# A change to a kernel

A Trainium2 kernel in raw Bass for eight cores. Each change is traced through the code before it is run; then its result is given, and at the end why.

## The inputs

From the reference program:

~~~python
D_MODEL = 1024
BATCH = 8
SEQ = 2048
DEPTH = 1
HEAD_DIM = 64
N_HEADS_A = 8
N_KV_A = 2
N_HEADS_B = 8
N_KV_B = 2
WIDTH_A = N_HEADS_A * HEAD_DIM
WIDTH_B = N_HEADS_B * HEAD_DIM
MIX_WIDTH = WIDTH_A + WIDTH_B
KV_A = N_KV_A * HEAD_DIM
KV_B = N_KV_B * HEAD_DIM
SPLIT_SIZES = (WIDTH_A, KV_A, KV_A, WIDTH_A, WIDTH_B, KV_B, KV_B, WIDTH_B)
IN_COLS = sum(SPLIT_SIZES)
Q_BLOCK = 128
WINDOW = 128
GRID_W = 64
ROPE_THETA = 10000.0
N_BUCKETS = 32
MAX_DISTANCE = 128
EPS = 1e-6
MASK_VALUE = -1e30
def setup_inputs(seed: int = 0) -> dict:
    key = jax.random.key(seed)
    ks = jax.random.split(key, 14)
    f32 = jnp.float32
    x = jax.random.normal(ks[0], (BATCH, SEQ, D_MODEL), f32)
    c = jax.random.normal(ks[1], (BATCH, D_MODEL), f32)
    w_ada = jax.random.normal(ks[2], (DEPTH, D_MODEL, 3 * D_MODEL), f32) * (0.3 * D_MODEL ** -0.5)
    b_ada = jax.random.normal(ks[3], (DEPTH, 3 * D_MODEL), f32) * 0.01
    g_pre = 1.0 + 0.05 * jax.random.normal(ks[4], (DEPTH, D_MODEL), f32)
    g_post = 1.0 + 0.05 * jax.random.normal(ks[5], (DEPTH, D_MODEL), f32)
    w_in = jax.random.normal(ks[6], (DEPTH, D_MODEL, IN_COLS), f32) * D_MODEL ** -0.5
    qn_a = 1.0 + 0.05 * jax.random.normal(ks[7], (DEPTH, HEAD_DIM), f32)
    kn_a = 1.0 + 0.05 * jax.random.normal(ks[8], (DEPTH, HEAD_DIM), f32)
    sink_b = jax.random.normal(ks[9], (DEPTH, N_HEADS_B), f32)
    w_out = jax.random.normal(ks[10], (DEPTH, MIX_WIDTH, D_MODEL), f32) * MIX_WIDTH ** -0.5
    rel_table = jax.random.normal(ks[11], (N_BUCKETS, N_HEADS_B), f32) * 0.5
    return {"x": x, "c": c, "w_ada": w_ada, "b_ada": b_ada, "g_pre": g_pre,
            "g_post": g_post, "w_in": w_in, "qn_a": qn_a, "kn_a": kn_a,
            "sink_b": sink_b, "w_out": w_out, "rel_table": rel_table}
~~~

## The kernel

This version passes the check below. Parts that the changes do not touch are left out, as marked.

~~~python
import contextlib
import numpy as np
import concourse.bass as bass
import concourse.mybir as mybir
from concourse.bass_utils import run_bass_kernel_spmd
F32 = mybir.dt.float32
BF16 = mybir.dt.bfloat16
AF = mybir.ActivationFunctionType
ALU = mybir.AluOpType
AX = mybir.AxisListType
S = 2048
D = 1024
NT = 16
KC = 8
# ... lines 15 to 46 left out
def build_program():
    nc = bass.Bass("TRN2", target_bir_lowering=False)
    def din(name, shape):
        return nc.dram_tensor(name, list(shape), F32, kind="ExternalInput").ap()
# ... lines 51 to 69 left out
    out_d = nc.dram_tensor("out", [S, D], F32, kind="ExternalOutput").ap()
    row_t = nc.dram_tensor("row", [8, 512], F32, kind="Internal")
    scr_t = nc.dram_tensor("scr", [8, 128, 512], F32, kind="Internal")
# ... lines 73 to 78 left out
    with contextlib.ExitStack() as stack:
        TOTAL_WORDS = 52880
        big = stack.enter_context(nc.sbuf_tensor("big", [128, TOTAL_WORDS], F32))
        psum = stack.enter_context(nc.psum_tensor("psum", [128, 8, 512], F32))
        def sem(name):
            return stack.enter_context(nc.semaphore(name))
        off = [0]
        def region(words):
            o = off[0]
            off[0] += words
            return o
        o_hT = region(8192)
        o_G = region(8192)
        o_W = region(6144)
        o_QKA = region(5120)
        o_QB = region(4096)
        o_KB = region(1024)
        o_GG = region(1024)
        o_X = region(1024)
        o_V = region(2112)
# ... lines 99 to 105 stand in the diff
        def bf16v(o, nwords, parts=slice(0, 128)):
            return big[parts, o:o + nwords].bitcast(BF16)
        hT = bf16v(o_hT, 8192).rearrange("p (k t) -> p k t", k=8)
        GT = bf16v(o_G, 8192).rearrange("p (k t) -> p k t", k=8)
# ... lines 110 to 112 left out
        V66 = bf16v(o_V, 2112).rearrange("p (s d) -> p s d", s=64)
# ... lines 114 to 122 left out
        SLOT_WO = (0, 1, 2, 3, 5, 6, 7, 8)
        sm = [o_SM]
        def small(words):
            o = sm[0]
            sm[0] += words
            return o
        cbf = bf16v(small(192), 192)
        ident_bf, sel_q, sel_k = cbf[:, 0:128], cbf[:, 128:256], cbf[:, 256:384]
        c_sb = f32v(small(8), 8)
        e_sb = f32v(small(8), 8)
        cact_f = f32v(small(8), 8)
        cact_bf = bf16v(small(4), 4)
        modT = f32v(small(16), 16)
        a1 = f32v(small(8), 8)
        ss1 = f32v(small(16), 16)
        rstd1 = f32v(small(16), 16)
        ss5 = f32v(small(16), 16)
        rstd5 = f32v(small(16), 16)
        badaT = f32v(small(24), 24)
        gpreT = f32v(small(8), 8)
        gains = f32v(small(4), 4)
        ropec = f32v(small(192), 192)
# ... lines 145 to 155 stand in the diff
        cosT = f32v(o_A, 2048)
        sinT = f32v(o_A + 2048, 2048)
        xn = [bf16v(o_B + i * 512, 512) for i in range(4)] + [bf16v(o_G + 3072 + i * 512, 512) for i in range(4)]
# ... lines 159 to 165 left out
        rel33 = big[0:32, o_BT:o_BT + 8]
        oh = big[0:32, o_BT + 8:o_BT + 520]
        frow = big[0:8, o_BT + 520:o_BT + 1032]
# ... lines 169 to 175 stand in the diff
        P4 = [bf16v(o_B + 3072 + i * 768, 768).rearrange("p (h j) -> p h j", h=4) for i in range(2)]
        PTB = [bf16v(o_B + 4608 + i * 1536, 1536).rearrange("p (b q) -> p b q", b=24) for i in range(2)]
        NXR = 6
# ... lines 179 to 182 left out
        def bank(b, parts=slice(0, 128)):
            return psum[parts, b, :]
# ... lines 185 to 188 left out
        lo, hi = slice(0, 64), slice(64, 128)
        d_c, d_bada, d_gpre, d_gains, d_rope = sem("d_c"), sem("d_bada"), sem("d_gpre"), sem("d_gains"), sem("d_rope")
        d_rel, d_oh, d_madd, d_sink, d_cbf = sem("d_rel"), sem("d_oh"), sem("d_madd"), sem("d_sink"), sem("d_cbf")
        d_row, d_scr, d_bt, d_bgate, d_gpost = sem("d_row"), sem("d_scr"), sem("d_bt"), sem("d_bgate"), sem("d_gpost")
        d_wada = [sem(f"d_wada{i}") for i in range(4)]
        d_wgate = sem("d_wgate")
        d_xt = [sem(f"d_xt{i}") for i in range(NXT)]
        d_x2 = [sem(f"d_x2{i}") for i in range(NXT)]
        d_wk, d_wv = sem("d_wk"), sem("d_wv")
        d_wq = [sem(f"d_wq{i}") for i in range(2)]
        d_slot = [sem(f"d_slot{i}") for i in range(12)]
        d_wo = [sem(f"d_wo{i}") for i in range(8)]
        d_shuf = [sem(f"d_shuf{i}") for i in range(12)]
        d_ptb = [sem(f"d_ptb{i}") for i in range(2)]
        d_xr = [sem(f"d_xr{i}") for i in range(NXR)]
        d_out = [sem(f"d_out{i}") for i in range(3)]
        s_init, s_cexp, s_cact, s_mod, s_a1 = sem("s_init"), sem("s_cexp"), sem("s_cact"), sem("s_mod"), sem("s_a1")
        s_sq1, s_ln1, s_rstd, s_xn, s_T, s_hT = sem("s_sq1"), sem("s_ln1"), sem("s_rstd"), sem("s_xn"), sem("s_T"), sem("s_hT")
        s_rtab, s_brow, s_frow, s_nsink = sem("s_rtab"), sem("s_brow"), sem("s_frow"), sem("s_nsink")
        s_rmm, s_rsq, s_rss, s_rln, s_rrq = sem("s_rmm"), sem("s_rsq"), sem("s_rss"), sem("s_rln"), sem("s_rrq")
        s_rt, s_radd, s_rst = sem("s_rt"), sem("s_radd"), sem("s_rst")
        s_v, s_vev, s_pf, s_pfe = sem("s_v"), sem("s_vev"), sem("s_pf"), sem("s_pfe")
        s_qk, s_exp, s_pv, s_ar, s_apc, s_atr, s_ap = sem("s_qk"), sem("s_exp"), sem("s_pv"), sem("s_ar"), sem("s_apc"), sem("s_atr"), sem("s_ap")
# ... lines 212 to 219 stand in the diff
        def n_rt(r):
            return 11 * (r // 3) + (0, 3, 7)[r % 3]
        pre_jobs = [("kb", 0, 0), ("qb", 0, 0), ("qb", 1, 0), ("qb", 2, 0), ("qb", 3, 0), ("kb", 0, 1), ("kb", 0, 2), ("kb", 0, 3)]
        NP = len(pre_jobs)
        itersA = [(hp, qc, kb) for hp in range(4) for qc in range(4) for kb in range(NT)]
# ... lines 225 to 227 left out
        OB = (4, 5)
        def out_bank(tb):
            return (0, 2, 4)[tb % 3]
        nM = nA // 2
        others = [("gb", 3, 0)]
# ... lines 233 to 238 stand in the diff
            work[m].append(job + (0,))
            work[m + 1].append(job + (1,))
        for G in range(16):
            m0 = 8 * G
            if G == 0:
                place(m0, ("gb", 0, 0))
                place(m0 + 2, ("gb", 1, 0))
            else:
                for k in range(2):
                    if 2 * (G - 1) + k < len(others):
                        place(m0 + 2 * k, others[2 * (G - 1) + k])
            if G == 13:
                work[m0 + 2].append(("g1", 0, 0, 0))
                work[m0 + 3].append(("g2", 0, 0, 0))
            if G == 14:
                work[m0].append(("g1", 1, 0, 0))
                work[m0 + 1].append(("g2", 1, 0, 0))
            place(m0 + 4, ("ga", G // 4, G % 4))
# ... lines 257 to 268 stand in the diff
        def sp_program(e):
            e.dma_start(out=c_sb, in_=cT_d).then_inc(d_c, 16)
            e.dma_start(out=badaT, in_=badaT_d).then_inc(d_bada, 16)
# ... lines 272 to 285 left out
                e.dma_start(out=xt[tb], in_=x_v[tb]).then_inc(d_xt[tb], 16)
            for r in range(12):
                sp_shuffle(e, r, r // 3)
# ... lines 289 to 299 stand in the diff
                    e.dma_start(out=grow, in_=bgate_d).then_inc(d_bgate, 16)
                if n == 14:
                    e.wait_ge(s_f, number[("ga", 3, 0)] + 1)
# ... lines 303 to 307 left out
            for tb in range(NT - 1):
                e.wait_ge(s_yadd, tb + 1)
                e.dma_start(out=out_v[tb], in_=ytile[tb % 3]).then_inc(d_out[tb % 3], 16)
                if tb + NXR < NT:
                    sp_xr(e, tb + NXR)
            for u in range(2):
                e.wait_ge(s_yadd, NT + u)
                e.dma_start(out=out_v[NT - 1][:, u * 512:(u + 1) * 512], in_=ytile[(NT - 1) % 3][:, u * 512:(u + 1) * 512]).then_inc(d_out[(NT - 1) % 3], 16)
            for i in range(3):
                e.wait_ge(d_out[i], 16 * (len(range(i, NT, 3)) + (1 if i == (NT - 1) % 3 else 0)))
        def sp_xr(e, tb):
            e.dma_start(out=xr[tb % NXR], in_=x_v[tb].rearrange("p (k w) -> p k w", k=4)).then_inc(d_xr[tb % NXR], 16)
        def sp_shuffle(e, r, nt):
            tsl = slice(nt * 512, (nt + 1) * 512)
            st = stage[r % 4]
            e.wait_ge(s_rst, r + 1)
# ... lines 324 to 331 left out
        def pool_program(e):
# ... lines 333 to 341 left out
            for tab, a0 in ((cosT, 0), (sinT, 96)):
                e.tensor_tensor(out=tab.rearrange("p (r c) -> p r c", r=32), in0=ropec[:, a0:a0 + 32].unsqueeze(2).broadcast_to([128, 32, 64]),
                                in1=ropec[:, a0 + 32:a0 + 96].unsqueeze(1).broadcast_to([128, 32, 64]), op=ALU.mult).then_inc(s_rtab, 1)
# ... lines 345 to 371 left out
            e.wait_ge(s_rmm, 12)
            e.wait_ge(s_v, 8)
            for i in range(4):
# ... lines 375 to 388 stand in the diff
                    if ch == 4:
                        e.wait_ge(s_g2, 2)
                    e.dma_start(out=woslot[SLOT_WO[ch]], in_=wout_v[:, ch, :]).then_inc(d_wo[ch], 16)
            if n == 4 and hb == 1:
                e.wait_ge(s_f, number[("ga", 0, 3)] + 1)
                e.dma_start(out=wslot[SLOT_GA[3]], in_=wcol_v[8]).then_inc(d_slot[SLOT_GA[3]], 16)
            if n == 11 and hb == 1:
                e.wait_ge(s_f, number[("qb", 3, 3)] + 1)
                e.dma_start(out=wgate, in_=wada_v[4]).then_inc(d_wgate, 16)
            if n == 12 and hb == 1:
                e.wait_ge(s_f, number[("gb", 3, 3)] + 1)
                e.wait_ge(s_g1, 1)
                e.dma_start(out=wgate, in_=wada_v[5]).then_inc(d_wgate, 16)
        def pool_xn(e, nt, tiles, r):
# ... lines 403 to 407 left out
            for i in tiles:
                tb = 4 * nt + i
                e.tensor_scalar(out=xn[4 * (nt % 2) + i], in0=xt[tb % NXT], scalar1=rstd1[:, tb:tb + 1], scalar2=1.0, op0=ALU.mult, op1=ALU.mult).then_inc(s_xn, 1)
        def pool_rope(e, r):
# ... lines 412 to 415 left out
            if r % 3 == 0:
                e.tensor_tensor(out=a[lo, 0, :], in0=a[lo, 0, :], in1=b[lo, 0, :], op=ALU.subtract).then_inc(s_radd, 1)
                e.wait_ge(s_radd, 2 * r + 1)
                e.tensor_tensor(out=a[hi, 0, :], in0=a[hi, 0, :], in1=b[hi, 0, :], op=ALU.add).then_inc(s_radd, 1)
# ... lines 420 to 442 stand in the diff
            e.matmul(bank(6, slice(0, 8)), rel33, oh, start=True, stop=True).then_inc(s_brow, 1)
            e.wait_ge(d_cbf, 16)
            pe_transpose(e, 0, (0, 1, 2, 3))
            e.wait_ge(s_cact, 4)
            for cb in range(4):
                e.wait_ge(d_wada[cb], 16)
                for j in range(4):
                    fc = cb * 4 + j
                    for kc in range(KC):
                        mm = e.matmul(bank(7)[:, fc:fc + 1], wab[cb][:, kc, j * 128:(j + 1) * 128], cact_bf[:, kc:kc + 1],
                                      start=(kc == 0), stop=(kc == KC - 1))
                mm.then_inc(s_mod, 1)
# ... lines 455 to 475 left out
            for i in range(1, len(pre_jobs)):
                pe_pre(e, i)
# ... lines 478 to 510 stand in the diff
                    pe_gate(e, a)
                elif k == "g2":
                    pe_gate_bcast(e, a)
                else:
                    pe_feat(e, k, a, b, part)
        def pe_transpose(e, nt, fills):
            for f in fills:
# ... lines 518 to 520 left out
                for i in range(4):
                    e.wait_ge(s_xn, 4 * nt + i + 1)
                    for k in range(2):
                        kc = 2 * f + k
                        mm = e.transpose(tps[:, k, i * 128:(i + 1) * 128], xn[4 * (nt % 2) + i][:, kc * 128:(kc + 1) * 128], ident_bf)
                mm.then_inc(s_T, 1)
        def pe_rope_proj(e, r, nt):
            ba, bb = rope_banks(r)
            tsl = slice(nt * 512, (nt + 1) * 512)
# ... lines 530 to 538 left out
            else:
                c0 = 128 + 256 * (r % 3 - 1)
                cols = ((ba, c0), (bb, c0 + 128))
            for b, c0 in cols:
                for kc in range(KC):
                    if r % 3 == 0:
                        e.wait_ge(s_hT, 8 * nt + kc + 1)
                    mm = e.matmul(bank(b), Wqkv[:, kc, c0:c0 + 128], hT[:, kc, tsl], start=(kc == 0), stop=(kc == KC - 1))
            mm.then_inc(s_rmm, 1)
        def pe_rope_sum(e, r):
# ... lines 549 to 551 left out
            if r % 3 == 0:
                e.matmul(bank(6), sel_k, sq[r % 2][:, 0, :], start=True, stop=True).then_inc(s_rss, 1)
            else:
                e.matmul(bank(6), sel_q, sq[r % 2][:, 0, :], start=True, stop=False)
                e.matmul(bank(6), sel_q, sq[r % 2][:, 1, :], start=False, stop=True).then_inc(s_rss, 1)
        def pe_v(e, i):
# ... lines 558 to 562 left out
            for half in range(2):
                tb = 2 * i + half
                for kc in range(KC):
                    mm = e.matmul(bank(7)[:, half * 256:(half + 1) * 256], hT[:, kc, tb * 128:(tb + 1) * 128], Wqkv[:, kc, 640:896],
                                  start=(kc == 0), stop=(kc == KC - 1))
            mm.then_inc(s_v, 1)
        def pe_pre(e, i):
# ... lines 570 to 577 left out
            for kc in range(KC):
                mm = e.matmul(bank(i % 2), wslot[slot][:, kc, :], hT[:, kc, nt * 512:(nt + 1) * 512], start=(kc == 0), stop=(kc == KC - 1))
            mm.then_inc(s_pf, 1)
        def pe_a_qk(e, i):
            hp, qc, kb = itersA[i]
            sL, sU = a_banks(i)
            if hp == 0 and qc == 0 and kb % 4 == 0:
                e.wait_ge(d_shuf[3 * (kb // 4)], 64)
            if hp % 2 == 0 and kb == 0:
                e.wait_ge(d_shuf[3 * qc + 1 + hp // 2], 128)
            if i == 0:
                e.wait_ge(s_pfe, NP)
            if i == 1:
                e.wait_ge(s_rt, n_rt(11))
                e.wait_ge(s_rsq, 11)
            if i >= 2:
                e.wait_ge(s_exp, i - 1)
            qsl, ksl = slice(qc * 512, (qc + 1) * 512), slice(kb * 128, (kb + 1) * 128)
            e.matmul(bank(sL), QKA[lo, 4, ksl], QKA[lo, hp, qsl], start=True, stop=True)
            e.matmul(bank(sU), QKA[hi, 4, ksl], QKA[hi, hp, qsl], start=True, stop=True).then_inc(s_qk, 1)
        def pe_a_pv(e, i):
            hp, qc, kb = itersA[i]
            g = i // NT
            pt = PT[i % 4]
            if i == 0:
                e.wait_ge(s_rt, n_rt(12))
                e.wait_ge(s_vev, 8)
            e.wait_ge(s_exp, i + 1)
            for u in range(2):
                if kb == 0 and g >= 1:
                    e.wait_ge(s_apc, 2 * g - 1 + u)
                for t in range(4):
                    mm = e.matmul(bank(OB[u])[:, 66 * t:66 * t + 65], pt[:, u, 128 * t:128 * t + 128], V66[:, 4 * kb + u, 0:65],
                                  start=(kb == 0 and t == 0), stop=(kb == NT - 1 and t == 3))
            mm.then_inc(s_pv, 1)
# ... lines 613 to 619 stand in the diff
            mm.then_inc(s_atr, 1)
        def pe_wait_bank6(e, job):
            k = order6[job]
            if k == 0:
                e.wait_ge(s_rln, 12)
# ... lines 625 to 630 stand in the diff
            elif kind == "g1":
                e.wait_ge(s_gr, 2 * a + 1)
            elif kind == "g2":
                e.wait_ge(s_gg, a + 1)
            else:
                e.wait_ge(s_fev, number[(kind, a, b)] + 1)
        def pe_feat(e, k, j, nt, part):
            if k == "qb":
                slot = SLOT_QB[j]
            elif k == "gb":
                slot = SLOT_GB[j]
                if nt == 0 and part == 0:
                    e.wait_ge(d_slot[slot], 16)
            else:
                slot = SLOT_GA[j]
                if nt == 0 and part == 0:
                    e.wait_ge(d_slot[slot], 32 if j == 3 else 16)
            if part == 0:
                pe_wait_bank6(e, (k, j, nt))
            for kc in range(4 * part, 4 * part + 4):
                mm = e.matmul(bank(6), wslot[slot][:, kc, :], hT[:, kc, nt * 512:(nt + 1) * 512], start=(kc == 0), stop=(kc == KC - 1))
            if part == 1:
                mm.then_inc(s_f, 1)
        def pe_gate(e, n):
            e.wait_ge(d_wgate, 16 * (n + 1))
            pe_wait_bank6(e, ("g1", n, 0))
            for kc in range(KC):
                mm = e.matmul(bank(6, slice(0, 1)), cact_bf[:, kc:kc + 1], wgate[:, kc, :], start=(kc == 0), stop=(kc == KC - 1))
            mm.then_inc(s_g1, 1)
        def pe_gate_bcast(e, n):
            pe_wait_bank6(e, ("g2", n, 0))
            e.wait_ge(s_gr, 2 * n + 2)
            e.matmul(bank(6), ones_f[0:1, :], grow[:, n * 512:(n + 1) * 512], start=True, stop=True).then_inc(s_g2, 1)
        def pe_b_qk(e, n, h):
            j, parts = 2 * (h // 4) + h % 2, (lo, hi)[(h // 2) % 2]
            c0, c1 = keys(n)
            ksl = slice(128 * (n - 1 + c0), 128 * (n - 1 + c1))
            qsl = slice(128 * n, 128 * (n + 1))
            if n == 0 and h == 0:
                e.wait_ge(s_pfe, NP)
                e.wait_ge(s_vev, 8)
            else:
                e.wait_ge(s_ttr, 8 * n + h)
# ... lines 674 to 689 stand in the diff
                e.wait_ge(s_ap, 13 + tb // 4)
            e.wait_ge(s_bo, tb + 1)
            if tb < 2:
# ... lines 693 to 697 left out
            for n in range(2):
                for ch in range(8):
                    mm = e.matmul(bank(b0 + n), GT[:, ch, tb * 128:(tb + 1) * 128], woslot[SLOT_WO[ch]][:, n * 512:(n + 1) * 512],
                                  start=(ch == 0), stop=(ch == 7))
            mm.then_inc(s_y, 1)
# ... lines 703 to 709 stand in the diff
            act_rope_rq(e, 0)
            act_x(e, 1, (0, 1, 2, 3))
            act_rope_sq(e, 2)
# ... lines 713 to 729 left out
            for i in range(len(pre_jobs)):
                act_pre(e, i)
            for m in range(nM + 2):
# ... lines 733 to 740 stand in the diff
            for tb in range(NT):
                b0 = out_bank(tb)
                yps = psum[:, b0:b0 + 2, :]
# ... lines 744 to 746 left out
                e.activation(out=rstd5[:, tb:tb + 1], in_=ss5[:, tb:tb + 1], func=AF.Ln, scale=1.0 / D, bias=4 * EPS).then_inc(s_yln, 1)
                e.wait_ge(s_yln, tb + 1)
                e.activation(out=rstd5[:, tb:tb + 1], in_=rstd5[:, tb:tb + 1], func=AF.Exp, scale=-0.5).then_inc(s_yrstd, 1)
        def act_x(e, nt, tiles):
# ... lines 751 to 756 left out
            if tiles[-1] == 3:
                bsl = slice(4 * nt, 4 * nt + 4)
                e.wait_ge(s_sq1, 4 * nt + 4)
                e.activation(out=rstd1[:, bsl], in_=ss1[:, bsl], func=AF.Ln, scale=1.0 / D, bias=EPS).then_inc(s_ln1, 1)
                e.wait_ge(s_ln1, nt + 1)
                e.activation(out=rstd1[:, bsl], in_=rstd1[:, bsl], func=AF.Exp, scale=-0.5).then_inc(s_rstd, 1)
        def act_rope_sq(e, r):
            ba, bb = rope_banks(r)
            e.wait_ge(s_rmm, r + 1)
            if r >= 2:
                e.wait_ge(s_rss, r - 1)
            if r % 3 == 0:
                e.activation(out=sq[r % 2][:, 0, :], in_=bank(ba), func=AF.Square).then_inc(s_rsq, 1)
            else:
                e.activation(out=sq[r % 2], in_=psum[:, ba:ba + 2, :], func=AF.Square).then_inc(s_rsq, 1)
        def act_rope_rq(e, r):
            e.wait_ge(s_rss, r + 1)
            if r >= 2:
                e.wait_ge(s_rst, r - 1)
            e.activation(out=rq[r % 2], in_=bank(6), func=AF.Ln, scale=1.0 / 64, bias=EPS).then_inc(s_rln, 1)
            e.wait_ge(s_rln, r + 1)
            e.activation(out=rq[r % 2], in_=rq[r % 2], func=AF.Exp, scale=-0.5).then_inc(s_rrq, 1)
        def act_v(e, i):
            e.wait_ge(s_v, i + 1)
            e.activation(out=V66[:, 8 * i:8 * i + 8, 0:64], in_=bank(7).rearrange("p (s d) -> p s d", s=8), func=AF.Copy).then_inc(s_vev, 1)
        def act_pre(e, i):
            k, j, nt = pre_jobs[i]
            tsl = slice(nt * 512, (nt + 1) * 512)
            e.wait_ge(s_pf, i + 1)
            if i == 0:
                e.wait_ge(s_xn, NT)
            e.activation(out=KB[:, tsl] if k == "kb" else QB[:, j, tsl], in_=bank(i % 2), func=AF.Copy).then_inc(s_pfe, 1)
        def act_a_exp(e, i):
# ... lines 790 to 795 left out
            e.activation(out=PT[i % 4], in_=psum[:, sL:sL + 2, :], func=AF.Exp, scale=0.125).then_inc(s_exp, 1)
        def act_tanh(e, k, j, nt):
            g = gate_number[(k, j, nt)]
            e.wait_ge(s_fev, number[(k, j, nt)] + 1)
# ... lines 800 to 820 stand in the diff
            e.wait_ge(s_cact, 1)
            e.reciprocal(out=e_sb, in_=e_sb).then_inc(s_cact, 1)
            e.wait_ge(s_cact, 2)
            e.tensor_tensor(out=cact_f, in0=c_sb, in1=e_sb, op=ALU.mult).then_inc(s_cact, 1)
# ... lines 825 to 830 left out
            e.tensor_scalar(out=nsink, in0=sinkb, scalar1=-1.0, scalar2=1.0, op0=ALU.mult, op1=ALU.mult).then_inc(s_nsink, 1)
            e.wait_ge(s_brow, 1)
            e.wait_ge(d_madd, 16)
            e.scalar_tensor_tensor(out=frow, in0=bank(6, slice(0, 8)), scalar=8.0, in1=madd, op0=ALU.mult, op1=ALU.add).then_inc(s_frow, 1)
# ... lines 835 to 837 left out
            e.tensor_tensor(out=modT, in0=bank(7)[:, 0:16], in1=badaT[:, 0:16], op=ALU.add).then_inc(s_a1, 1)
            e.wait_ge(s_a1, 1)
            e.scalar_tensor_tensor(out=a1, in0=modT[:, 8:16], scalar=1.0, in1=gpreT, op0=ALU.add, op1=ALU.mult).then_inc(s_a1, 1)
# ... lines 841 to 863 left out
            e.wait_ge(s_rst, 12)
            e.memset(ones_f, 1.0).then_inc(s_init, 1)
            e.wait_ge(d_cbf, 16)
            e.tensor_copy(out=ident_f, in_=ident_bf).then_inc(s_init, 1)
            e.wait_ge(d_shuf[10], 128)
            e.wait_ge(d_shuf[11], 128)
            e.wait_ge(d_bt, 16)
            e.wait_ge(s_nsink, 1)
            for m in range(nM + 5):
# ... lines 873 to 902 stand in the diff
            if tb >= 3:
                e.wait_ge(d_out[yi], 16 * (tb // 3))
            if tb < NT - 1:
                e.scalar_tensor_tensor(out=ytile[yi].rearrange("p (u q) -> p u q", u=2), in0=psum[:, b0:b0 + 2, :], scalar=rstd5[:, tb:tb + 1],
                                       in1=GG.rearrange("p (u q) -> p u q", u=2), op0=ALU.mult, op1=ALU.mult).then_inc(s_yt, 1)
# ... lines 908 to 910 left out
                e.tensor_tensor(out=y4, in0=y4, in1=xr[xi], op=ALU.add).then_inc(s_yadd, 1)
                return
            e.wait_ge(d_xr[xi], 16 * (tb // NXR + 1))
            for u in range(2):
                usl = slice(u * 512, (u + 1) * 512)
                e.scalar_tensor_tensor(out=ytile[yi][:, usl], in0=bank(b0 + u), scalar=rstd5[:, tb:tb + 1], in1=GG[:, usl],
                                       op0=ALU.mult, op1=ALU.mult).then_inc(s_yt, 1)
                e.wait_ge(s_yt, tb + 1 + u)
                y2 = ytile[yi][:, usl].rearrange("p (k w) -> p k w", k=2)
                e.tensor_tensor(out=y2, in0=y2, in1=xr[xi][:, 2 * u:2 * u + 2, :], op=ALU.add).then_inc(s_yadd, 1)
        def dve_hT(e, nt, fills):
            for f in fills:
                src = bank_bf(t_bank(nt, f)).rearrange("p (k t) -> p k t", k=2)
                e.wait_ge(s_T, 4 * nt + f + 1)
                for k in range(2):
                    kc = 2 * f + k
                    e.tensor_scalar(out=hT[:, kc, nt * 512:(nt + 1) * 512], in0=src[:, k, :], scalar1=a1[:, kc:kc + 1], scalar2=modT[:, kc:kc + 1],
                                    op0=ALU.mult, op1=ALU.add).then_inc(s_hT, 1)
        def dve_rope_t(e, r, nt):
            ba, bb = rope_banks(r)
            tsl = slice(nt * 512, (nt + 1) * 512)
# ... lines 932 to 935 left out
            if r >= 2:
                e.wait_ge(s_rst, r - 1)
            if r % 3 == 0:
                g = gains[:, 2:3]
                e.scalar_tensor_tensor(out=a[:, 0, :], in0=bank(ba), scalar=g, in1=cosT[:, tsl], op0=ALU.mult, op1=ALU.mult).then_inc(s_rt, 1)
                e.scalar_tensor_tensor(out=b[lo, 0, :], in0=bank(ba, hi), scalar=g[hi], in1=sinT[hi, tsl], op0=ALU.mult, op1=ALU.mult).then_inc(s_rt, 1)
                e.scalar_tensor_tensor(out=b[hi, 0, :], in0=bank(ba, lo), scalar=g[lo], in1=sinT[lo, tsl], op0=ALU.mult, op1=ALU.mult).then_inc(s_rt, 1)
            else:
                gf, gs = gains[:, 0:1], gains[:, 1:2]
                e.scalar_tensor_tensor(out=a[:, 0, :], in0=bank(ba), scalar=gf, in1=cosT[:, tsl], op0=ALU.mult, op1=ALU.mult).then_inc(s_rt, 1)
                e.scalar_tensor_tensor(out=b[:, 0, :], in0=bank(bb), scalar=gs, in1=sinT[:, tsl], op0=ALU.mult, op1=ALU.mult).then_inc(s_rt, 1)
                e.scalar_tensor_tensor(out=a[:, 1, :], in0=bank(bb), scalar=gs, in1=cosT[:, tsl], op0=ALU.mult, op1=ALU.mult).then_inc(s_rt, 1)
                e.scalar_tensor_tensor(out=b[:, 1, :], in0=bank(ba), scalar=gf, in1=sinT[:, tsl], op0=ALU.mult, op1=ALU.mult).then_inc(s_rt, 1)
        def dve_rope_out(e, r):
# ... lines 950 to 955 left out
            else:
                e.tensor_tensor(out=stage[r % 4], in0=t1[r % 2], in1=rq[r % 2].unsqueeze(1).broadcast_to([128, 2, 512]), op=ALU.mult).then_inc(s_rst, 1)
        def dve_a_norm(e, g):
            ops = psum[:, OB[0]:OB[1] + 1, 0:264].rearrange("p u (t d) -> p u t d", t=4)
            o4 = On.rearrange("p (t u d) -> p t u d", t=4, u=2)
            e.wait_ge(s_pv, NT * (g + 1))
            e.reciprocal(out=rc.rearrange("p (u t) -> p u t", u=2), in_=ops[:, :, :, 64]).then_inc(s_ar, 1)
# ... lines 963 to 965 left out
            for u in range(2):
                e.tensor_tensor(out=o4[:, :, u, :], in0=ops[:, u, :, 0:64], in1=rc[:, 4 * u:4 * u + 4].unsqueeze(2).broadcast_to([128, 4, 64]),
                                op=ALU.mult).then_inc(s_apc, 1)
        def dve_a_post(e, g):
            hp, qc = g // 4, g % 4
            qsl = slice(qc * 512, (qc + 1) * 512)
            e.wait_ge(s_atr, g + 1)
            e.wait_ge(s_gt, gate_number[("ga", hp, qc)] + 1)
            e.tensor_tensor(out=GT[:, hp, qsl], in0=bank(6), in1=GT[:, hp, qsl], op=ALU.mult).then_inc(s_ap, 1)
        def dve_feat(e, k, j, nt):
            tsl = slice(nt * 512, (nt + 1) * 512)
            e.wait_ge(s_f, number[(k, j, nt)] + 1)
            if k == "qb":
                e.tensor_copy(out=QB[:, j, tsl], in_=bank(6)).then_inc(s_fev, 1)
            else:
                g = gate_number[(k, j, nt)]
                if g >= 2:
                    e.wait_ge(s_gt, g - 1)
                e.tensor_copy(out=xg[g % 2], in_=bank(6)).then_inc(s_fev, 1)
        def dve_gt(e, k, j, nt):
            g = gate_number[(k, j, nt)]
            e.wait_ge(s_tanh, g + 1)
            e.scalar_tensor_tensor(out=GT[:, j if k == "ga" else 4 + j, nt * 512:(nt + 1) * 512], in0=etmp[g % 2], scalar=1.0, in1=xg[g % 2],
                                   op0=ALU.add, op1=ALU.mult).then_inc(s_gt, 1)
        def dve_gate_row(e, n):
            nsl = slice(n * 512, (n + 1) * 512)
            e.wait_ge(d_bgate, 16)
            e.wait_ge(d_gpost, 16)
            e.wait_ge(s_g1, n + 1)
            e.tensor_tensor(out=grow[:, nsl], in0=bank(6, slice(0, 1)), in1=grow[:, nsl], op=ALU.add).then_inc(s_gr, 1)
            e.wait_ge(s_gr, 2 * n + 1)
            e.tensor_tensor(out=grow[:, nsl], in0=grow[:, nsl], in1=GG[0:1, nsl], op=ALU.mult).then_inc(s_gr, 1)
        def dve_gate_copy(e, n):
            e.wait_ge(s_g2, n + 1)
            e.tensor_copy(out=GG[:, n * 512:(n + 1) * 512], in_=bank(6)).then_inc(s_gg, 1)
        def dve_b_scores(e, n, h):
            hb = h // 4
# ... lines 1003 to 1030 stand in the diff
                            op=ALU.mult).then_inc(s_bo, 1)
        with nc.Block() as block:
            @block.sync
            def _(e):
                sp_program(e)
            @block.gpsimd
            def _(e):
                pool_program(e)
            @block.tensor
            def _(e):
                pe_program(e)
            @block.scalar
            def _(e):
                act_program(e)
            @block.vector
            def _(e):
# ... lines 1047 to 1121 left out
~~~

## The check

Each version is built for the chip and then run in the instruction-level simulator with its race detector on. The run must end, and the outputs must be finite and agree with the reference within bounds. A version can fail by a data race, a semaphore race, a deadlock, NaN or inf, wrong values, a read of memory that it has not written, or a refusal by the build. The simulator fills memory that was never written with NaN and refuses most reads of bytes that still belong to an earlier tile.

## Change 1, to the kernel above

~~~diff
--- before.py
+++ after.py
@@ -99,7 +99,7 @@
         o_BT = region(3072)
         o_A = region(4096)
         o_B = region(7680)
-        o_SM = region(1024)
+        o_SM = region(1032)
         assert off[0] <= TOTAL_WORDS
         def f32v(o, n, parts=slice(0, 128)):
             return big[parts, o:o + n]
@@ -145,11 +145,12 @@
         sinkb = f32v(small(8), 8)
         nsink = f32v(small(8), 8)
         nm = f32v(small(128), 128)
-        den = f32v(small(128), 128)
+        den = f32v(small(4), 4)
+        ident_f = f32v(small(128), 128)
         es = f32v(small(128), 128)
         ones_f = ropec[:, 0:128]
         rc = f32v(small(8), 8)
-        assert sm[0] <= o_SM + 1024
+        assert sm[0] <= o_SM + 1032
         wab = [bf16v(o_G + i * 2048, 2048).rearrange("p (k n) -> p k n", k=8) for i in range(4)]
         xt = [f32v(o_QB + i * 1024, 1024) for i in range(7)] + [f32v(o_BT + 1544, 1024)]
         NXT = len(xt)
@@ -169,7 +170,7 @@
         madd = big[0:8, o_BT + 1032:o_BT + 1544]
         PT = [bf16v(o_A + i * 512, 512).rearrange("p (u q) -> p u q", u=2) for i in range(4)]
         On = f32v(o_A + 2048, 512)
-        ident_f = f32v(o_A + 2560, 128)
+        OnB = f32v(o_A + 2560, 512)
         etmp = [f32v(o_A + 3072 + i * 512, 512) for i in range(2)]
         xg = [f32v(o_X + i * 512, 512) for i in range(2)]
         s4 = [f32v(o_B + i * 1536, 1536).rearrange("p (h j) -> p h j", h=4) for i in range(2)]
@@ -212,8 +213,8 @@
         s_f, s_fev, s_tanh, s_gt = sem("s_f"), sem("s_fev"), sem("s_tanh"), sem("s_gt")
         s_g1, s_gr, s_g2, s_gg = sem("s_g1"), sem("s_gr"), sem("s_g2"), sem("s_gg")
         s_bqk, s_ttr, s_bts, s_bex, s_bes = sem("s_bqk"), sem("s_ttr"), sem("s_bts"), sem("s_bex"), sem("s_bes")
-        s_bden, s_br, s_bn, s_bpv, s_bo = sem("s_bden"), sem("s_br"), sem("s_bn"), sem("s_bpv"), sem("s_bo")
-        s_bp0, s_bsh = sem("s_bp0"), sem("s_bsh")
+        s_bden, s_br, s_bon, s_bpv, s_btr, s_bo = sem("s_bden"), sem("s_br"), sem("s_bon"), sem("s_bpv"), sem("s_btr"), sem("s_bo")
+        s_bp0 = sem("s_bp0")
         s_y, s_ysq, s_yln, s_yrstd, s_yt, s_yadd = sem("s_y"), sem("s_ysq"), sem("s_yln"), sem("s_yrstd"), sem("s_yt"), sem("s_yadd")
         def rope_banks(r):
             return (2, 3) if r % 2 == 0 else (4, 5)
@@ -233,6 +234,7 @@
         for nt in range(1, 4):
             others += [("qb", j, nt) for j in range(4)] + [("gb", j, nt) for j in range(4)]
         work = [[] for _ in range(nM)]
+        early = [[] for _ in range(nM)]
         feats = []
         def place(m, job):
             feats.append(job)
@@ -257,12 +259,15 @@
             if G == 0:
                 place(m0 + 6, ("gb", 2, 0))
             else:
-                work[m0 + 6].append(("atr", G - 1, 0, 0))
-                work[m0 + 7].append(("bpv", G - 1, 0, 0))
+                early[m0 + 6].append(("atr", G - 1, 0, 0))
+                work[m0 + 6].append(("bpv", G - 1, 0, 0))
+                early[m0 + 7].append(("bpv", G - 1, 1, 0))
+                work[m0 + 7].append(("btr", G - 1, 0, 0))
         number = {job: k for k, job in enumerate(feats)}
         gates = [job for job in feats if job[0] in ("ga", "gb")]
         gate_number = {job: k for k, job in enumerate(gates)}
-        in_bank6 = [w[0:3] for ws in work for w in ws if w[3] == 0] + [("atr", 15, 0), ("bpv", NT - 1, 0)]
+        in_bank6 = [w[0:3] for m in range(nM) for w in early[m] + work[m] if w[3] == 0]
+        in_bank6 += [("atr", 15, 0), ("bpv", NT - 1, 0), ("bpv", NT - 1, 1), ("btr", NT - 1, 0)]
         order6 = {job: k for k, job in enumerate(in_bank6)}
         def keys(n):
             return (1 if n == 0 else 0), (2 if n == NT - 1 else 3)
@@ -289,11 +294,11 @@
             e.dma_start(out=GG[0:1, :], in_=gpost_d).then_inc(d_gpost, 16)
             for n in range(NT):
                 for hb in range(2):
-                    e.wait_ge(s_bn, 4 * (2 * n + hb) + 4)
+                    e.wait_ge(s_bex, 8 * n + 4 * hb + 4)
                     if n == 0:
                         e.wait_ge(s_bp0, hb + 1)
                     if n >= 2:
-                        e.wait_ge(s_bpv, n - 1)
+                        e.wait_ge(s_bpv, 2 * (n - 1))
                     e.dma_start_transpose(out=PTB[n % 2][:, 12 * hb:12 * hb + 12, :], in_=P4[hb].rearrange("p h j -> p (h j)")).then_inc(d_ptb[hb], 16)
                 if n == 10:
                     e.wait_ge(s_fev, number[("ga", 2, 3)] + 1)
@@ -375,14 +380,14 @@
                 e.dma_start(out=wslot[SLOT_GB[i]], in_=wcol_v[9 + i]).then_inc(d_slot[SLOT_GB[i]], 16)
                 if i < 3:
                     e.dma_start(out=wslot[SLOT_GA[i]], in_=wcol_v[5 + i]).then_inc(d_slot[SLOT_GA[i]], 16)
-            for m in range(nM + 3):
-                q = (m - 6) // 4
-                if m >= 6 and m % 4 == 2:
-                    pool_b_norm(e, q // 2, q % 2)
-                if m < nM:
-                    pool_b_shift(e, m // 8, m % 8)
-                if m >= 6 and m % 4 == 2:
-                    pool_late_loads(e, q // 2, q % 2)
+            e.wait_ge(s_rss, 12)
+            e.wait_ge(s_rst, 12)
+            for hb in range(2):
+                e.memset(P4[hb][:, :, 0:128], 0.0).then_inc(s_bp0, 1)
+            for n in (4, 11, 12, 13, 14):
+                for hb in range(2):
+                    e.wait_ge(s_bex, 8 * n + 4 * hb + 4)
+                    pool_late_loads(e, n, hb)
         def pool_late_loads(e, n, hb):
             if n >= 13 and n < 15:
                 for ch in (4 * (n - 13) + 2 * hb, 4 * (n - 13) + 2 * hb + 1):
@@ -420,23 +425,6 @@
             else:
                 e.tensor_tensor(out=a[:, 0, :], in0=a[:, 0, :], in1=b[:, 0, :], op=ALU.subtract).then_inc(s_radd, 1)
                 e.tensor_tensor(out=a[:, 1, :], in0=a[:, 1, :], in1=b[:, 1, :], op=ALU.add).then_inc(s_radd, 1)
-        def pool_b_norm(e, n, hb):
-            c0, c1 = keys(n)
-            jsl = slice(128 * c0, 128 * c1)
-            i0 = 8 * n + 4 * hb
-            e.wait_ge(s_br, 2 * n + hb + 1)
-            if n == 0:
-                e.memset(P4[hb][:, :, 0:128], 0.0).then_inc(s_bp0, 1)
-            if n >= 1:
-                e.wait_ge(d_ptb[hb], 16 * n)
-            for h in range(4):
-                e.tensor_scalar(out=P4[hb][:, h, jsl], in0=s4[hb][:, h, jsl], scalar1=den[:, i0 + h:i0 + h + 1], scalar2=1.0,
-                                op0=ALU.mult, op1=ALU.mult).then_inc(s_bn, 1)
-        def pool_b_shift(e, n, h):
-            c0, c1 = keys(n)
-            t = s4[h // 4][:, h % 4, 128 * c0:128 * c1]
-            e.wait_ge(s_ttr, 8 * n + h + 1)
-            e.tensor_scalar(out=t, in0=t, scalar1=-1.0, scalar2=nm[:, 8 * n + h:8 * n + h + 1], op0=ALU.mult, op1=ALU.add).then_inc(s_bsh, 1)
         def pe_program(e):
             e.wait_ge(d_rel, 16)
             e.wait_ge(d_oh, 16)
@@ -478,33 +466,30 @@
             pe_a_qk(e, 0)
             pe_a_qk(e, 1)
             for m in range(nM):
-                seam = m % 8 in (7, 0)
                 if m + 1 < nM:
                     pe_a_qk(e, 2 * m + 2)
+                    pe_a_qk(e, 2 * m + 3)
                 pe_b_qk(e, m // 8, m % 8)
-                if seam:
-                    pe_work(e, m)
-                else:
-                    pe_a_pv(e, 2 * m)
-                if m + 1 < nM:
-                    pe_a_qk(e, 2 * m + 3)
-                if seam:
-                    pe_a_pv(e, 2 * m)
+                pe_work(e, early[m])
+                pe_a_pv(e, 2 * m)
                 pe_a_pv(e, 2 * m + 1)
-                if not seam:
-                    pe_work(e, m)
+                pe_work(e, work[m])
             for ch in range(8):
                 e.wait_ge(d_wo[ch], 16)
             for tb in range(NT):
                 pe_out(e, tb)
                 if tb == 1:
                     pe_a_tr(e, 15)
-                if tb == 3:
-                    pe_b_pv(e, NT - 1)
-        def pe_work(e, m):
-            for k, a, b, part in work[m]:
+                if tb in (3, 4):
+                    pe_b_pv(e, NT - 1, tb - 3)
+                if tb == 5:
+                    pe_b_tr(e, NT - 1)
+        def pe_work(e, jobs):
+            for k, a, b, part in jobs:
                 if k == "bpv":
-                    pe_b_pv(e, a)
+                    pe_b_pv(e, a, b)
+                elif k == "btr":
+                    pe_b_tr(e, a)
                 elif k == "atr":
                     pe_a_tr(e, a)
                 elif k == "g1":
@@ -613,7 +598,7 @@
         def pe_a_tr(e, g):
             pe_wait_bank6(e, ("atr", g, 0))
             if g == 0:
-                e.wait_ge(s_init, 7)
+                e.wait_ge(s_init, 6)
             e.wait_ge(s_apc, 2 * g + 2)
             for t in range(4):
                 mm = e.transpose(bank(6)[:, 128 * t:128 * t + 128], On[:, 128 * t:128 * t + 128], ident_f)
@@ -625,6 +610,8 @@
                 return
             kind, a, b = in_bank6[k - 1]
             if kind == "bpv":
+                e.wait_ge(s_bon, 2 * a + b + 1)
+            elif kind == "btr":
                 e.wait_ge(s_bo, a + 1)
             elif kind == "atr":
                 e.wait_ge(s_ap, a + 1)
@@ -674,16 +661,21 @@
             if h == 0 and n % 4 == 0 and n >= 4:
                 e.wait_ge(s_fev, number[("qb", 3, n // 4)] + 1)
             e.matmul(bank(7)[:, 0:128 * (c1 - c0)], QB[parts, j, qsl], KB[parts, ksl], start=True, stop=True).then_inc(s_bqk, 1)
-        def pe_b_pv(e, n):
+        def pe_b_pv(e, n, hb):
             c0, c1 = keys(n)
-            pt = PTB[n % 2].rearrange("p (g u j c) q -> p g u j c q", g=2, u=2, j=2)
-            pe_wait_bank6(e, ("bpv", n, 0))
-            for hb in range(2):
-                e.wait_ge(d_ptb[hb], 16 * (n + 1))
-            for c in range(c0, c1):
-                for u, parts in ((0, lo), (1, hi)):
-                    mm = e.matmul(bank(6, parts), V66[:, 4 * (n - 1 + c) + 2 + u, 0:64], pt[:, :, u, :, c, :], start=(c == c0), stop=(c == c1 - 1))
+            pe_wait_bank6(e, ("bpv", n, hb))
+            e.wait_ge(d_ptb[hb], 16 * (n + 1))
+            for h in range(4):
+                for c in range(c0, c1):
+                    mm = e.matmul(bank(6)[:, 66 * h:66 * h + 65], PTB[n % 2][:, 12 * hb + 3 * h + c, :], V66[:, 4 * (n - 1 + c) + 2 + h // 2, 0:65],
+                                  start=(h == 0 and c == c0), stop=(h == 3 and c == c1 - 1))
             mm.then_inc(s_bpv, 1)
+        def pe_b_tr(e, n):
+            pe_wait_bank6(e, ("btr", n, 0))
+            e.wait_ge(s_bon, 2 * n + 2)
+            for j in range(4):
+                mm = e.transpose(bank(6)[:, 128 * j:128 * j + 128], OnB[:, 128 * j:128 * j + 128], ident_f)
+            mm.then_inc(s_btr, 1)
         def pe_out(e, tb):
             b0 = out_bank(tb)
             if tb % 4 == 0:
@@ -703,7 +695,7 @@
         def act_program(e):
             e.wait_ge(d_c, 16)
             e.activation(out=e_sb, in_=c_sb, func=AF.Exp, scale=-1.0).then_inc(s_cexp, 1)
-            e.wait_ge(s_init, 5)
+            e.wait_ge(s_init, 4)
             act_x(e, 0, (0, 1, 2, 3))
             act_rope_sq(e, 0)
             act_rope_sq(e, 1)
@@ -733,8 +725,8 @@
                 if m < nM:
                     act_a_exp(e, 2 * m)
                     act_a_exp(e, 2 * m + 1)
-                if m >= 2 and m % 2 == 0:
-                    act_b_exp(e, (m - 2) // 2)
+                if 1 <= m <= nM:
+                    act_b_exp(e, (m - 1) // 8, (m - 1) % 8)
                 for k, a, b, part in (work[m - 2] if m >= 2 else ()):
                     if k in ("ga", "gb") and part == 1:
                         act_tanh(e, k, a, b)
@@ -800,21 +792,26 @@
             if g >= 2:
                 e.wait_ge(s_gt, g - 1)
             e.activation(out=etmp[g % 2], in_=xg[g % 2], func=AF.Tanh, scale=0.5).then_inc(s_tanh, 1)
-        def act_b_exp(e, p):
-            n, j = p // 4, p % 4
+        def act_b_exp(e, n, h):
             c0, c1 = keys(n)
-            t = s4[j // 2][:, 2 * (j % 2):2 * (j % 2) + 2, 128 * c0:128 * c1]
-            if j % 2 == 1:
-                i0 = 8 * n + 4 * (j // 2)
-                e.wait_ge(s_bts, p // 2 + 1)
+            jsl = slice(128 * c0, 128 * c1)
+            hb = h // 4
+            if h % 4 == 0:
+                if n == 0:
+                    e.wait_ge(s_bp0, hb + 1)
+                else:
+                    e.wait_ge(d_ptb[hb], 16 * n)
+            e.wait_ge(s_ttr, 8 * n + h + 1)
+            e.activation(out=P4[hb][:, h % 4, jsl], in_=s4[hb][:, h % 4, jsl], func=AF.Exp, scale=-1.0,
+                         bias=nm[:, 8 * n + h:8 * n + h + 1]).then_inc(s_bex, 1)
+            if h % 4 == 3:
+                i0 = 8 * n + h - 3
+                e.wait_ge(s_bts, 2 * n + h // 4 + 1)
                 e.activation(out=es[:, i0:i0 + 4], in_=es[:, i0:i0 + 4], func=AF.Exp).then_inc(s_bes, 1)
-            e.wait_ge(s_bsh, 2 * p + 2)
-            e.activation(out=t, in_=t, func=AF.Exp).then_inc(s_bex, 1)
         def dve_program(e):
-            e.memset(V66.rearrange("p (b u) d -> p b u d", u=4)[:, :, 0:2, 64:65], 1.0).then_inc(s_init, 1)
+            e.memset(V66[:, :, 64:65], 1.0).then_inc(s_init, 1)
             e.memset(ss1, 0.0).then_inc(s_init, 1)
             e.memset(ss5, 0.0).then_inc(s_init, 1)
-            e.memset(den, 0.0).then_inc(s_init, 1)
             e.memset(nm, 0.0).then_inc(s_init, 1)
             e.wait_ge(s_cexp, 1)
             e.tensor_scalar(out=e_sb, in0=e_sb, scalar1=1.0, scalar2=1.0, op0=ALU.add, op1=ALU.mult).then_inc(s_cact, 1)
@@ -873,30 +870,35 @@
                 G, k8 = m // 8, m % 8
                 if m < nM:
                     dve_b_scores(e, G, k8)
-                for k, a, b, part in (work[m] if m < nM else ()):
-                    if k == "bpv":
-                        dve_b_out(e, a)
-                    elif k == "atr":
-                        dve_a_post(e, a)
-                    elif k == "g1":
-                        dve_gate_row(e, a)
-                    elif k == "g2":
-                        dve_gate_copy(e, a)
-                    elif part == 1:
-                        dve_feat(e, k, a, b)
+                dve_work(e, early[m] if m < nM else ())
                 if m < nM and k8 == 7:
                     dve_a_norm(e, G)
+                dve_work(e, work[m] if m < nM else ())
                 for k, a, b, part in (work[m - 3] if 3 <= m < nM + 3 else ()):
                     if k in ("ga", "gb") and part == 1:
                         dve_gt(e, k, a, b)
-                if m >= 5 and m % 4 == 1 and m < nM + 2:
-                    dve_b_den(e, (m - 5) // 8, (m - 5) // 4 % 2)
             for tb in range(NT):
                 dve_y(e, tb)
                 if tb == 1:
                     dve_a_post(e, 15)
-                if tb == 3:
+                if tb in (3, 4):
+                    dve_b_norm(e, NT - 1, tb - 3)
+                if tb == 5:
                     dve_b_out(e, NT - 1)
+        def dve_work(e, jobs):
+            for k, a, b, part in jobs:
+                if k == "bpv":
+                    dve_b_norm(e, a, b)
+                elif k == "btr":
+                    dve_b_out(e, a)
+                elif k == "atr":
+                    dve_a_post(e, a)
+                elif k == "g1":
+                    dve_gate_row(e, a)
+                elif k == "g2":
+                    dve_gate_copy(e, a)
+                elif part == 1:
+                    dve_feat(e, k, a, b)
         def dve_y(e, tb):
             b0, yi, xi = out_bank(tb), tb % 3, tb % NXR
             e.wait_ge(s_yrstd, tb + 1)
@@ -1003,28 +1005,30 @@
             c0, c1 = keys(n)
             jsl = slice(128 * c0, 128 * c1)
             e.wait_ge(s_bqk, 8 * n + h + 1)
-            if n >= 1 and h % 4 == 0:
-                e.wait_ge(s_bn, 4 * (2 * (n - 1) + hb) + 4)
+            if n >= 1:
+                e.wait_ge(s_bex, 8 * (n - 1) + h + 1)
             e.tensor_tensor_reduce(out=s4[hb][:, h % 4, jsl], in0=bank(7)[:, 0:128 * (c1 - c0)], in1=BT[:, h, jsl], scale=-0.125,
                                    scalar=nsink[:, h:h + 1], op0=ALU.add, op1=ALU.min, accum_out=nm[:, 8 * n + h:8 * n + h + 1]).then_inc(s_ttr, 1)
             if h % 4 == 3:
                 i0 = 8 * n + h - 3
                 e.wait_ge(s_ttr, 8 * n + h + 1)
                 e.tensor_tensor(out=es[:, i0:i0 + 4], in0=nm[:, i0:i0 + 4], in1=sinkb[:, h - 3:h + 1], op=ALU.add).then_inc(s_bts, 1)
-        def dve_b_den(e, n, hb):
-            c0, c1 = keys(n)
-            i0 = 8 * n + 4 * hb
+        def dve_b_norm(e, n, hb):
             k = 2 * n + hb
-            e.wait_ge(s_bex, 2 * k + 2)
-            e.tensor_reduce(out=den[:, i0:i0 + 4], in_=s4[hb][:, :, 128 * c0:128 * c1], axis=AX.X, op=ALU.add).then_inc(s_bden, 1)
-            e.wait_ge(s_bden, 2 * k + 1)
+            ops = bank(6)[:, 0:264].rearrange("p (u j d) -> p u j d", u=2, j=2)
+            o4 = OnB[:, 256 * hb:256 * hb + 256].rearrange("p (j u d) -> p u j d", j=2, u=2)
+            e.wait_ge(s_bpv, k + 1)
             e.wait_ge(s_bes, k + 1)
-            e.tensor_tensor(out=den[:, i0:i0 + 4], in0=den[:, i0:i0 + 4], in1=es[:, i0:i0 + 4], op=ALU.add).then_inc(s_bden, 1)
-            e.wait_ge(s_bden, 2 * k + 2)
-            e.reciprocal(out=den[:, i0:i0 + 4], in_=den[:, i0:i0 + 4]).then_inc(s_br, 1)
+            e.tensor_tensor(out=den.rearrange("p (u j) -> p u j", u=2), in0=ops[:, :, :, 64],
+                            in1=es[:, 4 * k:4 * k + 4].rearrange("p (u j) -> p u j", u=2), op=ALU.add).then_inc(s_bden, 1)
+            e.wait_ge(s_bden, k + 1)
+            e.reciprocal(out=den, in_=den).then_inc(s_br, 1)
+            e.wait_ge(s_br, k + 1)
+            e.tensor_tensor(out=o4, in0=ops[:, :, :, 0:64], in1=den.rearrange("p (u j) -> p u j", u=2).unsqueeze(3).broadcast_to([128, 2, 2, 64]),
+                            op=ALU.mult).then_inc(s_bon, 1)
         def dve_b_out(e, n):
             nsl = slice(128 * n, 128 * (n + 1))
-            e.wait_ge(s_bpv, n + 1)
+            e.wait_ge(s_btr, n + 1)
             if n % 4 == 0:
                 e.wait_ge(s_gt, gate_number[("gb", 3, n // 4)] + 1)
             e.tensor_tensor(out=GT[:, 4:8, nsl], in0=bank(6).rearrange("p (j q) -> p j q", j=4), in1=GT[:, 4:8, nsl],
~~~

### Trace

1. Hunks in order.
   - `o_SM` grows to 1032 words. `den` shrinks to 4 words and `ident_f` moves into the small area.
   - `OnB` takes `o_A + 2560`, 512 words.
   - `s_bn` and `s_bsh` go; `s_bon` and `s_btr` come.
   - The schedule gains `early`, two `bpv` jobs and one `btr` job per block, with `in_bank6` rebuilt.
   - SP waits on `s_bex` and on `s_bpv` at `2 * (n - 1)`.
   - Pool loses shift and norm, and keeps the P4 memsets and late loads.
   - PE reorders qk/pv; `pe_b_pv` now puts queries on partitions; `pe_b_tr` is new.
   - ACT's exp reads s4 and writes P4. `s_init` counts drop by one.
   - DVE gets `dve_b_norm`, `dve_work` and new waits in the scores.

2. Space. The regions are 8192+8192+6144+5120+4096+1024+1024+1024+2112+3072+4096+7680+1032 = 52808, at most 52880 words. The small area: 536 through `ropec`, then 8+8+128+4+128+128+8 = 948, under 1032. `OnB` covers o_A+2560 to 3072, where `etmp` begins, and `On` ends at 2560. `OnB` overlays the tail of `sinT`, whose readers are DVE rope ops. DVE waits `s_rst` 12 before the loop, so the overlay is closed.

3. `s_init`. Increments are now V66, ss1, ss5, nm (4), ones_f (5), ident_f (6). ACT waits 4 and `pe_a_tr` waits 6. `pe_b_tr(0)` follows `pe_a_tr(0)` on PE, so its `ident_f` is covered. The memset `V66[:, :, 64:65]` covers all 64 slots, so the ones column exists for slots 4b+2 and 4b+3. `act_v` writes only 0:64. Every byte of the 0:65 operand is written.

4. Head layout. `PTB[...][:, 12 * hb + 3 * h + c, :]` holds keys on partitions and queries along free, since P4 flattens as h·384 + c·128. The product gives queries by 65. The V slot `2 + h // 2` matches the old u in block index 12g+6u+3j+c. `o4` places head (u, j) at 256hb+128j+64u+d, so transposing block 2hb+j puts u·64+d on partitions, which `GT[:, 4:8, nsl]` expects. The values agree.

5. Accumulation bits in bank 6. Only `h == 0 and c == c0` has start. The Trainium skill's PSUM page says the start matmul clears the bits of the whole bank in the written quadrants, and that a later matmul without it overwrites where bits are clear. Heads use disjoint columns 66h to 66h+64; the last ends at 263, within 264. DVE reads only 0:64 and 64. For n = 0, c0 = 1 and for n = 15, c1 = 2, and the start/stop conditions follow those bounds. No stale sum enters.

6. Exp. s4 holds -0.125(qk+BT) and nm the minimum with nsink. The old shift gave nm - s4; `scale=-1.0, bias=nm[...]` gives the same. Dividing after PV by the ones-column sum plus `es` is the same softmax with sink.

7. P4 and s4 hazards. ACT waits `s_bp0` at n = 0, or `d_ptb[hb]` at 16n for later n, before the first of four writes. That covers the previous transpose's read. DVE scores wait `s_bex` ≥ 8(n-1)+h+1, so head h's s4 was consumed. SP waits 8n+4hb+4: for n = 0, hb = 0 that is 4, after heads 0 to 3. Columns 0:128 at n = 0 are zeroed, with `s_bp0` awaited. At n = 15 the last third is stale finite data from n = 14, unused by PV.

8. Does PTB reuse count right? At n = 2, SP waits `s_bpv` ≥ 2, both halves of block 0. At n = 15 it waits 28, blocks 0 to 13. PTB[n%2] was last read by block n-2, so both agree.

9. Bank 6 order. PE runs early[m], two pv, then work[m]; `in_bank6` lists early[m] + work[m]. For G = 1: m = 14 has early atr(0), work bpv(0,0); m = 15 has early bpv(0,1), work btr(0). The waits are: bpv0 on `s_ap`, bpv1 on `s_bon` 1, btr on `s_bon` 2, the next job on `s_bo`. Does an early job split a feature's two parts? `place` uses m0..m0+5, plus m0+6 and m0+7 only for G = 0, where early is empty. No split.

10. `den` and `OnB` reuse on DVE. Norm k+1 writes `den` after waiting `s_bpv` k+2. That PE job, directly or through btr, waited on `s_bon` k+1, so the earlier reads are finished. In-place steps have `s_bden` and `s_br` waits. `OnB` of block n-1 was read by btr; DVE awaited `s_btr` in `dve_b_out` before the next norm.

11. Deadlock. DVE at m = 15: scores, norm(0,1), a_norm(1), b_out(0). PE at 15: qk 32 and 33, b_qk, bpv1, pv 30 and 31, btr. The orders match. `s_bes` 2 comes from head 7 at ACT iteration 8. qk(2m+3) needs exp(2m+1). To reach it ACT needs b_exp(m-2) and older tanh, from PE work already issued. At m = 127 no further qk is issued, and ACT's m = 128 handles head 127.
   Gates: b_out(12) is at m = 111, while gb(3,3) runs at 104 and 105 with its gt at 108.
   Tail: PE does out 3, bpv0, out 4, bpv1, out 5, btr; DVE does y3, norm0, y4, norm1, y5, b_out. pe_out(15) waits `s_bo` 16, after btr. No cycle appears.

12. Operands. `in0=ops[...]` is the only PSUM tensor of each DVE op. The o4 output needs three free dims; the Trainium skill's DVE page gives this tensor-tensor form three 3-D patterns, and its SBUF page counts partitions separately. The fp32 transposes mirror `pe_a_tr`. The bias is a [128,1] column. All are legal.

13. Late loads lost `pool_b_norm`'s ordering. At n = 13 chunks 0 to 3 need their slots free. Pool earlier waited `s_f` for gb(3,3) at n = 12, hb = 1, the last of `others`. ga(3,·) runs until m = 125, but slot 4 is skipped in `SLOT_WO`; its identity is in unseen lines. Chunk 4 waits `s_g2` 2. Every printed wait remains.

14. P4's earlier tenants. The memset previously followed the DVE chain including `d_shuf`; now it waits `s_rss` 12 and `s_rst` 12. These cover PE's `sq` readers and DVE's `t1`/`rq` readers. The overlay lines are left out. Only if `stage` lies there would a shuffle DMA still be reading. The printed lines show no such overlap.

15. Weighing. Counts, layouts and the bank-6 sequence all close. The riskiest access is the early P4 memset, closed by `e.wait_ge(s_rss, 12)` and `e.wait_ge(s_rst, 12)` as far as printed lines show. Next is `dve_b_norm` against bank 6, closed by `e.wait_ge(s_bon, 2 * a + b + 1)`. The forecast is a pass, with a data race at the P4 overlay as the residual risk.

Verdict before the run: it passes the check (chance of passing: 82 in 100).

### Result

The version passed the check. It also gave the right result on a Trainium2 chip.

## Why change 1 passed

A near version failed with a data race:

~~~text
RaceCondition: Single-core race (core 0)
WRITE(big) without proper synchronization with prior op READ(big) which is PE instruction #572, but this WRITE is only synchronized with PE instructions through #563.
Prior Instruction I-1203 :  PE Matmult out=[dt.float32@psum_set+3072:[[4096, 128], [1, 512]]] in=[dt.bfloat16@big_set+94336:[[105760, 128], [1, 512]], dt.bfloat16@big_set+103680:[[105760, 128], [1, 128]]] start_tensor_calc=True stop_tensor_calc=False tile_size=(128, 128) tile_position=(0, 0) 
Current Instruction I-428 :  PL Memset out=[dt.bfloat16@big_set+94336:[[105760, 128], [384, 4], [1, 128]]] mode=Const constant=0  update:S[s_bp0]++1
~~~

From that version to this one:

~~~diff
--- before.py
+++ after.py
@@ -381,4 +381,6 @@
                 if i < 3:
                     e.dma_start(out=wslot[SLOT_GA[i]], in_=wcol_v[5 + i]).then_inc(d_slot[SLOT_GA[i]], 16)
+            e.wait_ge(s_rss, 12)
+            e.wait_ge(s_rst, 12)
             for hb in range(2):
                 e.memset(P4[hb][:, :, 0:128], 0.0).then_inc(s_bp0, 1)
~~~

The change moves the P4 zeroing. It used to sit in `pool_b_norm` behind `e.wait_ge(s_br, 2 * n + hb + 1)`, a DVE signal given after DVE's `e.wait_ge(s_rst, 12)`. It is now issued by Pool without waiting for any block-B work. P4[0] starts at word 44096 + 3072 = 47168, which is bf16 element 94336, the address of both accesses in the message.

The reader is a PE matmul into bank 6 (offset 3072 = 6·512) with start set and stop unset. Its 128-column operand at 103680 is `sel_q`. That is `pe_rope_sum`'s first matmul on `sq[r % 2][:, 0, :]`, so a `sq` tile occupies those bytes.

In the near version Pool had waited for `s_rmm` 12 and `s_v` 8 in the printed lines, and the message says the memset was ordered only through PE instruction #563, while the read is #572. `e.wait_ge(s_rss, 12)` waits for the last `pe_rope_sum`, and matmuls complete in program order by the TensorE page, so every `sq` read is over. `e.wait_ge(s_rst, 12)` does the same for the later rope stages. The deciding rule, that a write must be ordered after an earlier read of the same bytes, comes from the message.

The trace in hindsight. The forecast was right. Step 14 decided it: it asked who held P4's bytes before and named the `s_rss` and `s_rst` waits that the near version lacks. One detail of step 2 is false: `OnB`, at `o_A + 2560`, lies on words 512 to 1024 of the 2048-word `sinT`, not on its tail. The conclusion there stands, because the `s_rst` 12 wait covers all the rope reads of `sinT`. Steps 13 and 14 rested partly on left-out lines: the slot assignments, and the places of `sq`, `stage` and `t1`. The message now fixes one `sq` tile at P4[0]. The clean run, race detector on, also settles step 14's doubt that a shuffle DMA might still be reading there, and step 13's doubt about the late loads, for this schedule.

To carry over. When a change moves a buffer's first write to an earlier place in its engine's queue, list every earlier tenant of those bytes. Find the wait that orders the write after each tenant's last reader, including the waits lost with the removed block.
